# A change to a kernel

A Trainium2 kernel in Tile. Each change is traced through the code before it is run; then its result is given, and at the end why.

## The inputs

From the reference program:

~~~python
D_MODEL = 1024
BATCH = 1
SEQ = 512
DEPTH = 2
N_BRANCH = 4
MIX_W = D_MODEL // N_BRANCH
HEAD_DIM = 64
BLOCK = 128
A_HEADS = MIX_W // HEAD_DIM
A_KV = A_HEADS // 2
WINDOW = 128
B_HEADS = MIX_W // HEAD_DIM
B_KV = B_HEADS // 2
ROPE_THETA = 10000.0
GRID_W = 64
C_VDIM = HEAD_DIM
C_DIM = C_VDIM // 2
C_HEADS = MIX_W // C_VDIM
C_KV = C_HEADS // 2
D_HEADS = 4
D_KDIM = MIX_W // D_HEADS
D_VDIM = MIX_W // D_HEADS
CHUNK = 64
N_META = 16
FRONT = (-N_META) % BLOCK
META_END = FRONT + N_META
N_BUCKETS = 32
MAX_DIST = 128
D_FF = -(-(8 * D_MODEL) // (3 * 256)) * 256
RMS_EPS = 1e-6
MASK_VALUE = -1e30
F_FLOOR = 1e-30
IN_TOTAL = sum(IN_WIDTHS)
DEPTH_2 = 1
CTX_LEN = 256
N_FOURIER_GROUPS = 4
FOURIER_GROUP_DIM = 128
FOURIER_WIDTH = N_FOURIER_GROUPS * FOURIER_GROUP_DIM
DN_HEADS = 8
DN_HEAD_DIM = 128
DN_WIDTH = DN_HEADS * DN_HEAD_DIM
DN_CONV = 3
DN_CHUNK = 64
N_DIR = 2
N_BRANCH_2 = 2
D_FF_2 = 2816
FFN_CONV = 3
NORM_EPS = 1e-6
L2_EPS = 1e-6
OFF_F = 0
def setup_inputs(seed=0):
    out = dict(first_inputs(seed))
    for name, value in second_inputs(seed + 1).items():
        if name != "x":
            out[name + "_2"] = value
    return out
def setup_inputs(seed=0):
    import zlib
    import numpy as np
    out = dict(_drawn_inputs(seed))
    spreads = {}
    factors = {'attn_sink': 8.0,
     'qk_norm_q': 8.0,
     'qk_norm_k': 8.0,
     'ctx_2': 5.516,
     'c_ctx_2': 7.737,
     'b_ada_2': 3.713,
     'norm_pre_mix_2': 7.302,
     'norm_post_mix_2': 21.947,
     'norm_pre_ffn_2': 18.856,
     'norm_post_ffn_2': 33.124,
     'dn_norm_2': 8.0}
    for name, (base, spread) in spreads.items():
        noise = np.random.default_rng([zlib.crc32(name.encode()), seed]).standard_normal(out[name].shape)
        drawn = base * np.exp(spread * noise) if base else spread * noise
        out[name] = __import__('jax').numpy.asarray(drawn.astype(out[name].dtype))
    for name, factor in factors.items():
        out[name] = (out[name] * factor).astype(out[name].dtype)
    return out
~~~

## The kernel

This version passes the check below. Parts that the changes do not touch are left out, as marked.

~~~python
import math
from contextlib import ExitStack
import numpy as np
import concourse.bass as bass
import concourse.tile as tile
from concourse import mybir
from concourse._compat import with_exitstack
from concourse.masks import make_identity
F32 = mybir.dt.float32
F32R = mybir.dt.float32r
I32 = mybir.dt.int32
AF = mybir.ActivationFunctionType
# ... lines 13 to 16 left out
P = 128
D = 1024
KT = D // P
NM = 16
S = 512
T = NM + S
DEPTH = 2
TILES = [(0, NM)] + [(NM + P * i, NM + P * (i + 1)) for i in range(4)]
HALVES = [(0, T // 2), (T // 2, T)]
# ... lines 26 to 31 stand in the diff
DFF = 2816
DN = 128
# ... lines 34 to 38 left out
def shape_constants():
# ... lines 40 to 43 left out
    bucket = (n[:, None] >= steps[None, :]).sum(1) + np.where(rel > 0, 16, 0)
# ... lines 45 to 48 left out
    col = np.concatenate([np.arange(NM), np.tile(np.arange(64), 8)]).astype(np.float32)
    inv = (np.float32(10000.0) ** (-np.arange(0, 32, 2, dtype=np.float32) / np.float32(32))).astype(np.float32)
    ar, ac = row[:, None] * inv[None, :], col[:, None] * inv[None, :]
# ... lines 52 to 88 left out
class Builder:
    def __init__(self, ctx, tc, ins, consts, out, dbg=None, stop=None):
        self.ctx, self.tc, self.nc = ctx, tc, tc.nc
        self.I, self.C, self.out, self.dbg, self.stop = ins, consts, out, dbg or {}, stop
# ... lines 93 to 95 left out
        self.wst = e(tc.tile_pool(name="wst", bufs=3))
        self.wsp = e(tc.tile_pool(name="wsp", bufs=3))
        self.sm = e(tc.tile_pool(name="small", bufs=4))
        self.ps = e(tc.tile_pool(name="ps", bufs=2, space=PSUM))
        self.dr = e(tc.tile_pool(name="dr", bufs=1, space=DRAM))
    def nm(self, s):
        self.n += 1
        return f"{s}_{self.n}"
    def psum(self, tag):
        bufs = {"g": 2, "s": 2, "t": 3, "y": 1}[tag]
        return self.ps.tile([P, 512], F32, tag=tag, bufs=bufs, name=self.nm("ps" + tag))
    def small(self, w, tag="sm", dtype=F32):
        return self.sm.tile([P, w], dtype, tag=f"{tag}{w}", name=self.nm("sm"))
    def dump(self, name, ap, c0=0):
        if name in self.dbg:
            k = ap.shape[1]
            self.nc.sync.dma_start(self.dbg[name].rearrange("p (k n) -> p k n", k=k), ap[:, :, c0:])
# ... lines 113 to 116 left out
    def wload(self, src, kt, ncol, pairs=False):
        st = self.wst.tile([P, 1024], F32, tag="wst", name=self.nm("wst"))
        st = st[:, : kt * ncol].rearrange("p (k n) -> p k n", n=ncol)
        o = 0
        for s in src if isinstance(src, list) else [src]:
            n = s.shape[1]
            if pairs:
                s = s.rearrange("(u k c) n -> u c k n", u=2, k=2)
                for u in range(2):
                    self.nc.sync.dma_start(st[64 * u : 64 * u + 64, :, o : o + n], s[u])
            else:
                self.nc.sync.dma_start(st[:, :, o : o + n], s.rearrange("(k p) n -> p k n", p=P))
            o += n
        hi = self.wsp.tile([P, 1024], F32R, tag="wh", name=self.nm("wh"))
        lo = self.wsp.tile([P, 1024], F32R, tag="wl", name=self.nm("wl"))
        hi = hi[:, : kt * ncol].rearrange("p (k n) -> p k n", n=ncol)
        lo = lo[:, : kt * ncol].rearrange("p (k n) -> p k n", n=ncol)
        self.split(hi, lo, st)
        return hi, lo
# ... lines 136 to 152 left out
    def prep(self):
        nc, I, C = self.nc, self.I, self.C
# ... lines 155 to 183 left out
        with self.tc.tile_pool(name="prep", bufs=4, side="right") as pp:
# ... lines 185 to 195 left out
    def col(self, name, k):
        o = self.off[name] + k
        return self.vec[:, o : o + 1]
    def prep1(self):
        nc, I, C = self.nc, self.I, self.C
# ... lines 201 to 218 left out
    def shear(self, h, y0, y1, n=P):
        t = self.sh[h]
        return bass.AP(t.tensor, t.offset + 640 + y0, [[VW - 1, n], [P * VW, 4], [1, y1 - y0]])
    def load_h(self):
        nc, I, C = self.nc, self.I, self.C
        self.new_h()
        self.hdram = [self.dr.tile([P, KT, T], F32, name=f"hd{l}") for l in range(DEPTH)]
        with self.tc.tile_pool(name="loadh", bufs=1, side="right") as pp:
# ... lines 227 to 255 left out
    def norm_stats(self, h, c0, c1, pool, rb=None):
# ... lines 257 to 275 left out
        nc.vector.tensor_scalar(v[:, cs], v[:, cs], -0.5, 1.5, ALU.mult, ALU.add)
        nc.vector.tensor_mul(rb[:, cs], rb[:, cs], v[:, cs])
        return rb
    def gained(self, h, gname, l, cols):
        nc = self.nc
        c0, c1 = cols
        xh = self.xp.tile([P, KT, T], F32R, tag="xh", name=self.nm("xh"))
        xl = self.xp.tile([P, KT, T], F32R, tag="xl", name=self.nm("xl"))
        for k in range(KT):
            g = self.col(gname, l * KT + k)
            nc.scalar.activation(xh[:, k, c0:c1], h[:, k, c0:c1], AF.Copy, scale=g)
            nc.vector.scalar_tensor_tensor(
                xl[:, k, c0:c1], h[:, k, c0:c1], g, xh[:, k, c0:c1].bitcast(F32), ALU.mult, ALU.subtract
# ... lines 289 to 292 left out
    def fm(self, W, mc, X, chunks, evac, kt=KT, tag="g", rows=P):
        (wh, wl), (xh, xl) = W, X
        for a, b in chunks:
            ps = self.psum(tag)
            self.gemm(
                ps[:rows, : b - a], kt, lambda k: (wh[:, k, mc], wl[:, k, mc]), lambda k: (xh[:, k, a:b], xl[:, k, a:b])
            )
            with self.tc.high_priority(offset=AHEAD):
                evac(ps[:, : b - a], a, b)
    def tblock(self, W, X, rb, pool, meta=True):
        nc = self.nc
        raw = pool.tile([P, T], F32, tag="qkf", bufs=RB, name=self.nm("tbl"))
        self.fm(W, slice(0, P), X, HALVES, lambda ps, a, b: nc.vector.tensor_mul(raw[:, a:b], ps, rb[:, a:b]))
        ps = self.psum("t").rearrange("p (i n) -> p i n", n=P)
# ... lines 307 to 313 left out
    def tmaj(self, ps, Ws, X, a, b, kt=KT):
        xh, xl = X
        o = 0
        for wh, wl in Ws:
            w = wh.shape[2]
            self.gemm(ps[: b - a, o : o + w], kt, lambda k: (xh[:, k, a:b], xl[:, k, a:b]), lambda k: (wh[:, k], wl[:, k]))
            o += w
# ... lines 321 to 326 stand in the diff
        qt = list(enumerate(TILES))[l:]
        qch = HALVES if l == 0 else MAIN
        c0, c1 = qch[0][0], T
# ... lines 330 to 335 stand in the diff
            with self.tc.tile_pool(name=f"norm{l}", bufs=2) as np_:
                rb = self.norm_stats(self.h, 0, T, np_, self.mp.tile([P, T], F32, name="rb"))
                X = self.gained(self.h, "ln_mix", l, (0, T))
# ... lines 339 to 341 left out
            self.yp = pool(es, "y")
            self.merged = pool(es, "merged").tile([P, KT, T], F32, name="merged")
# ... lines 344 to 381 stand in the diff
            for k in range(KT):
                m = self.merged[:, k, c0:c1]
                nc.scalar.activation(mh[:, k, c0:c1], m, AF.Copy, scale=0.5)
                nc.vector.scalar_tensor_tensor(
                    ml[:, k, c0:c1], m, 0.5, mh[:, k, c0:c1].bitcast(F32), ALU.mult, ALU.subtract
# ... lines 387 to 389 left out
            for k in range(KT):
                W = self.wload(I["w_out"][l][:, P * k : P * k + P], KT, P)
                def evac(ps, a, b):
                    nc.vector.tensor_add(self.h[:, k, a:b], self.h[:, k, a:b], ps)
                self.fm(W, slice(0, P), (mh, ml), qch, evac)
        self.dump(f"hm{l}", self.h, c0)
        if self.stop == f"mix{l}":
            return
        self.ffn1(l, qch)
        self.dump(f"h{l + 1}", self.h, c0)
    def new_h(self):
        self.hes = ExitStack()
# ... lines 402 to 408 stand in the diff
    def gate(self, n, k, w, X, rb, qch, g, pool=False):
        nc = self.nc
        o = 2816 + D * n + P * k
        W = self.wload(w[:, o : o + P], KT, P)
        def ev(ps, a, b):
            if pool:
                nc.scalar.copy(g[:, a:b], ps)
                nc.gpsimd.tensor_mul(g[:, a:b], g[:, a:b], rb[:, a:b])
            else:
                nc.vector.tensor_mul(g[:, a:b], ps, rb[:, a:b])
# ... lines 419 to 450 stand in the diff
        self.scanmask = hp.tile([P, T], F32, name="scanmask")
        nc.gpsimd.dma_start(self.scanmask, self.C["scanmask"])
        go = hp.tile([P, 64], F32, name="go")
        self.bcast(go, I["hgrn_out_norm"][l], 64)
        QD = [hp.tile([P, 2, T], F32, name=self.nm("qd")) for _ in range(2)]
        SP = [hp.tile([P, T], F32, name=self.nm("sp")) for _ in range(4)]
        SN = [hp.tile([P, T], F32, name=self.nm("sn")) for _ in range(4)]
        V = hp.tile([P, 5, 256], F32, name="vd")
        G = hp.tile([P, 5, 256], F32, name="gd")
        for i in range(2):
            W = self.wload(w[:, 1536 + P * i : 1664 + P * i], KT, P)
            def ev_q(ps, a, b):
                for h in range(2):
                    r = slice(64 * h, 64 * h + 64)
                    for d in range(2):
                        nc.vector.scalar_tensor_tensor(
                            QD[i][64 * d : 64 * d + 64, h, a:b], ps[r], 0.125, rb[r, a:b], ALU.mult, ALU.mult
                        )
            self.fm(W, slice(0, P), X, HALVES, ev_q)
            for h in (2 * i, 2 * i + 1):
                cols = [w[:, 1792 + 256 * f + 64 * h : 1856 + 256 * f + 64 * h] for f in range(2)]
                W = self.wload(cols, KT, P)
                def ev_z(ps, a, b):
                    z = hp.tile([P, T // 2], F32, tag="z", bufs=2, name=self.nm("z"))
                    nc.vector.tensor_mul(z, ps, rb[:, a:b])
                    nc.scalar.activation(SP[h][:, a:b], z, AF.Sigmoid)
                    nc.scalar.activation(SN[h][:, a:b], z, AF.Sigmoid, scale=-1.0)
                self.fm(W, slice(0, P), X, HALVES, ev_z)
                if l:
                    c, c1 = self.lb[:, h : h + 1], self.lb1[:, h : h + 1]
                    nc.vector.tensor_scalar(SP[h], SP[h], c1, c, ALU.mult, ALU.add)
                    nc.vector.tensor_scalar_mul(SN[h], SN[h], c1)
        for c in range(2):
            cs = slice(P * c, P * c + P)
            ps, ps0 = self.tblock(self.wload(w[:, 2304 + P * c : 2432 + P * c], KT, P), X, rb, hp)
            nc.scalar.copy(V[:, 1:, cs], ps)
            nc.scalar.copy(V[:NM, 0, cs], ps0)
        for c in range(2):
            cs = slice(P * c, P * c + P)
            ps, ps0 = self.tblock(self.wload(w[:, 2560 + P * c : 2688 + P * c], KT, P), X, rb, hp, l == 0)
            for n, i0, k, src in ((P, 1, 4, ps), (NM, 0, 1, ps0))[: 2 - l]:
# ... lines 492 to 495 left out
                v4 = lambda x: x.rearrange("p k (h e) -> p k h e", e=64)
# ... lines 497 to 508 stand in the diff
            o = O[:n, :, 64 * i0 : 64 * (i0 + k)].rearrange("p h (c e) -> p h c e", e=64)
# ... lines 510 to 512 left out
            v, r = (self.small(8, "dv")[:n, : 2 * k] for _ in range(2))
            nc.vector.tensor_reduce(v.rearrange("p (h c) -> p h c", h=2), sq, AX.X, ALU.add)
            nc.vector.tensor_scalar(v, v, 1.0 / 64, EPS, ALU.mult, ALU.add)
            self.rsqrt(r, v, 2 * k)
            nc.vector.tensor_mul(o, o, r.rearrange("p (h c) -> p h c", h=2).unsqueeze(3).to_broadcast([n, 2, k, 64]))
            g = G[:n, i0 : i0 + k, P * p : P * p + P].rearrange("p c (h e) -> p h c e", h=2)
# ... lines 519 to 525 left out
    def hgrn_head(self, l, h, Q2, f, kk, V, hp):
        nc = self.nc
        c0 = 0 if l == 0 else NM
        q = Q2[:, h % 2]
        def tile_(tag, bufs=1, shape=(P, T)):
            return hp.tile(list(shape), F32, tag=tag, bufs=bufs, name=self.nm(tag))
        F_, B_ = slice(0, 64), slice(64, P)
        f1, f2 = tile_("qs", 2), tile_("ks", 2)
# ... lines 534 to 539 left out
        nc.vector.tensor_tensor_scan(b[F_], self.scanmask[F_], f1[F_], 0.0, ALU.mult, ALU.add)
        nc.vector.tensor_tensor_scan(b[B_, ::-1], self.scanmask[B_, ::-1], f1[B_, ::-1], 0.0, ALU.mult, ALU.add)
        acc = tile_("acc", 2, (P, 4, P))
        acc0 = tile_("acc0", 2, (NM, NM))
        def chunk_mm(kt, qt, meta):
            ps = self.psum("s").rearrange("p (c n) -> p c n", c=4)
            for c in range(4):
                s = slice(NM + P * c, NM + P * c + P)
                nc.tensor.matmul(ps[:, c], kt[:, s], qt[:, s], start=True, stop=True)
            ps0 = None
            if meta:
                ps0 = self.psum("s")
                nc.tensor.matmul(ps0[:NM, :NM], kt[:, :NM], qt[:, :NM], start=True, stop=True)
            return ps, ps0
        ps, ps0 = chunk_mm(kk, q, l == 0)
# ... lines 555 to 557 left out
        for lev in range(7):
            m = 1 << lev
            a0 = c0 if m <= 8 else NM
# ... lines 561 to 566 left out
            ev = e[:, a0:T]
            nc.scalar.activation(ev, ev, AF.Abs)
            nc.scalar.activation(ev, ev, AF.Exp, scale=-1.0)
            qs, ks = tile_("qs", 2), tile_("ks", 2)
            nc.gpsimd.memset(qs, 0.0)
            nc.gpsimd.memset(ks, 0.0)
            for rows, hq, hk in ((F_, 1, 0), (B_, 0, 1)):
                ee = vw(e, rows)
                nc.vector.tensor_mul(vw(qs, rows)[:, :, hq], vw(q, rows)[:, :, hq], ee[:, :, hq])
                nc.gpsimd.tensor_mul(vw(ks, rows)[:, :, hk], vw(kk, rows)[:, :, hk], ee[:, :, hk])
            ps, ps0 = chunk_mm(ks, qs, a0 == 0)
# ... lines 578 to 583 stand in the diff
        nc.vector.tensor_sub(k5[B_], b5[B_], b5[B_, :, 0:1].to_broadcast([64, 4, P]))
        nc.vector.tensor_sub(kd[F_, :NM], b[F_, :NM], b[F_, NM - 1 : NM].to_broadcast([64, NM]))
# ... lines 586 to 594 left out
        nc.vector.tensor_mul(b[:, c0:], b[:, c0:], q[:, c0:])
        kt = tile_("kt", 1, (P, 5, P))
        ps = self.psum("t").rearrange("p (c n) -> p c n", c=4)
        for c in range(4):
            nc.tensor.transpose(ps[:, c], k5[:, c], self.ident)
        nc.scalar.copy(kt[:, 1:5], ps)
        ps = self.psum("t")
        nc.tensor.transpose(ps[:NM, :P], kd[:, :NM], self.ident)
        nc.scalar.copy(kt[:NM, 0], ps[:NM, :P])
        st = tile_("st", 2, (P, 5, 64))
        hs = slice(64 * h, 64 * h + 64)
        ps = self.psum("t").rearrange("p (c n) -> p c n", n=64)
        for c in range(5):
            n = NM if c == 0 else P
            nc.tensor.matmul(ps[:, c], kt[:n, c], V[:n, c, hs], start=True, stop=True)
        nc.vector.memset(st[F_, 0], 0.0)
        nc.vector.memset(st[B_, 4], 0.0)
        for c in range(4):
            nc.vector.scalar_tensor_tensor(
                st[F_, c + 1], st[F_, c], dec[F_, c : c + 1], ps[F_, c], ALU.mult, ALU.add
            )
        for c in range(4, 0, -1):
            nc.vector.scalar_tensor_tensor(
                st[B_, c - 1], st[B_, c], dec[B_, c : c + 1], ps[B_, c], ALU.mult, ALU.add
            )
        ps = self.psum("y").rearrange("p (c n) -> p c n", n=64)
        for c in range(5):
# ... lines 622 to 627 left out
            nc.tensor.matmul(ps[:n, c], at, V[:n, c, hs], start=True, stop=False)
# ... lines 629 to 636 left out
    def scores(self, ps, QK, h, a, b, c, d):
        (qh, ql), r = QK, slice(64 * (h // 2), 64 * (h // 2) + 64)
        for i, (x, k) in enumerate(((ql, qh), (qh, ql), (qh, qh))):
            self.nc.tensor.matmul(ps, x[r, h % 2, a:b], k[r, 2, c:d], start=(i == 0), stop=(i == 2))
    def new_qk(self, pool):
        return tuple(pool.tile([P, 3, T], F32R, tag=t, name=self.nm(t)) for t in ("qkh", "qkl"))
    def new_v(self, pool):
        return tuple(pool.tile([P, 5, P], F32R, tag=t, name=self.nm(t)) for t in ("vh", "vl"))
    def put_v(self, V, W, X, rb, tp):
        ps, ps0 = self.tblock(W, X, rb, tp)
        self.split(V[0][:, 1:], V[1][:, 1:], ps)
        self.split(V[0][:NM, 0], V[1][:NM, 0], ps0)
    def pv(self, i, ktiles, V, hp):
# ... lines 650 to 657 left out
        def head(h, p):
# ... lines 659 to 662 left out
            for k, (_, o) in enumerate(rest):
# ... lines 664 to 669 left out
            if j:
                mm = [(v[:, t], x[:, k, :, :n]) for k, (t, _) in enumerate(rest) for v, x in ((V[0], tl), (V[1], th), (V[0], th))]
                mh, ml = (hp.tile([NM, 2, P], F32R, tag=t, bufs=1, name=self.nm(t)) for t in ("pmh", "pml"))
                self.split(mh[:, :, :n], ml[:, :, :n], pm[:NM, h - 1 : h + 1, :n])
                mm += [(v[:NM, 0], x[:, :, :n]) for v, x in ((V[0], ml), (V[1], mh), (V[0], mh))]
# ... lines 675 to 683 stand in the diff
                for g in range(2):
                    r = slice(64 * g, 64 * g + 64)
                    nc.vector.scalar_tensor_tensor(
# ... lines 687 to 700 stand in the diff
        a2 = pool.tile([P, 4, 400], F32, name="biasA2")
        band = pool.tile([P, 384], F32, name="band")
        nc.sync.dma_start(band, self.C["band"])
# ... lines 704 to 709 left out
        if l == 0:
            a0 = pool.tile([NM, 4, 144], F32, name="biasA0")
# ... lines 712 to 724 stand in the diff
                0: ([(0, 144)], bA[0]),
                1: ([(0, 272)], bA[1]),
                2: ([(0, 400)], bA[2]),
                3: ([(0, 16), (144, 528)], bA[2]),
                4: ([(0, 16), (272, 528)], bA[2]),
            }[i]
            nk = sum(d - c for c, d in keys)
            first = {0: 1, 1: 1, 2: 1, 3: 2, 4: 3}[i]
            kt = [(0, 0)] + [(first + j, NM + P * j) for j in range((nk - NM) // P)]
            head, end = self.pv(i, kt, V, hp)
            for h in range(4):
                ps = self.psum("s")
                o = 0
                for c, d in keys:
                    self.scores(ps[:n, o : o + d - c], QK, h, a, b, c, d)
                    o += d - c
                p = hp.tile([P, 400], F32, tag="pa", bufs=5, name=self.nm("pa"))
                m, s, z = (self.small(1, "nm")[:n] for _ in range(3))
                nc.vector.tensor_tensor_reduce(
                    p[:n, :nk], ps[:n, :nk], bias[:n, h, :nk], 1.0, sink[:n, h : h + 1], ALU.add, ALU.max, m
                )
                nc.vector.tensor_scalar_mul(m, m, -1.0)
                nc.scalar.activation(z, sink[:n, h : h + 1], AF.Exp, bias=m)
                nc.scalar.activation(p[:n, :nk], p[:n, :nk], AF.Exp, bias=m, accum_out=s)
                nc.vector.tensor_add(z, z, s)
# ... lines 750 to 760 stand in the diff
        self.bcast(gq[:, 0], I["qk_norm_q"][l], 64)
        self.bcast(gq[:, 1], I["qk_norm_k"][l], 64)
        nc.vector.tensor_scalar_mul(gq[:, 0], gq[:, 0], 0.125)
        xs = tp.tile([P, 3, 5, 2, 64], F32, name=self.nm("bx"))
        for j in range(3):
            ps, ps0 = self.tblock(self.wload(w[:, 512 + P * j : 640 + P * j], KT, P), X, rb, tp)
            for n, i0, k, src in ((P, 1, 4, ps), (NM, 0, 1, ps0)):
                ti = slice(i0, i0 + k)
                t = tp.tile([P, 4, 2, 64], F32, tag="bt", bufs=3, name=self.nm("bt"))[:n, :k]
                x = tp.tile([P, 4, 2, 64], F32, tag="bt", bufs=3, name=self.nm("bt"))[:n, :k]
                src = (src if i0 else src.unsqueeze(1)).rearrange("p k (h c) -> p k h c", c=64)
                nc.scalar.activation(t, src, AF.Square)
                v, f = (self.small(8, "bv")[:n, : 2 * k] for _ in range(2))
                v2, f2 = (u.rearrange("p (k h) -> p k h", h=2) for u in (v, f))
                nc.vector.tensor_reduce(v2, t, AX.X, ALU.add)
                nc.vector.tensor_scalar(v, v, 1.0 / 64, EPS, ALU.mult, ALU.add)
                self.rsqrt(f, v, 2 * k)
                nc.vector.tensor_mul(x, src, f2.unsqueeze(3).to_broadcast([n, k, 2, 64]))
                nc.vector.tensor_mul(x, x, gq[:n, j // 2].unsqueeze(1).unsqueeze(1).to_broadcast([n, k, 2, 64]))
                tab = lambda c: rope[:n, ti, c].unsqueeze(2).to_broadcast([n, k, 2, 64])
                nc.vector.tensor_mul(t, x, tab(1))
                nc.vector.tensor_mul(x, x, tab(0))
# ... lines 783 to 788 stand in the diff
                for i in range(k):
                    x = xs[:n, g, i0 + i].rearrange("p h c -> p (h c)")
# ... lines 791 to 802 stand in the diff
            for h in range(4):
                m2 = self.small(2, "m2")
                pp = []
                for e, (c, d) in enumerate(HALVES):
                    ps = self.psum("s")
                    self.scores(ps[:n, : d - c], QK, h, a, b, c, d)
                    nc.vector.tensor_reduce(m2[:n, e : e + 1], ps[:n, : d - c], AX.X, ALU.max, negate=True)
                    pp.append(ps)
                m, s = self.small(1, "nm")[:n], self.small(2, "s2")[:n]
                nc.vector.tensor_tensor(m, m2[:n, 0:1], m2[:n, 1:2], ALU.min)
                p = hp.tile([P, T], F32, tag="pb", bufs=5, name=self.nm("pb"))
                for e, (c, d) in enumerate(HALVES):
                    nc.scalar.activation(p[:n, c:d], pp[e][:n, : d - c], AF.Exp, bias=m, accum_out=s[:, e : e + 1])
                z = self.small(1, "nm")[:n]
                nc.vector.tensor_add(z, s[:, 0:1], s[:, 1:2])
# ... lines 818 to 825 stand in the diff
        ks = kp.tile([P, 4, T], F32R, name=self.nm("ksc"))
        qs = kp.tile([P, 8, T], F32R, name=self.nm("qsc"))
        for j in range(4):
            r = slice(32 * j, 32 * j + 32)
            self.stack(qs[:, 2 * j : 2 * j + 2], [(32 * i, x[r, 0:2]) for i, x in enumerate((hi, hi, lo, lo))])
            self.stack(ks[:, j], [(32 * i, x[r, 2]) for i, x in enumerate((hi, lo, hi, lo))])
        QS = [qs[:, 2 * (2 * (h // 2) + c) + h % 2] for h in range(4) for c in range(2)]
        KS = [ks[:, j] for j in range(4)]
# ... lines 834 to 840 stand in the diff
        lp = hp.tile([P, 4, 32], F32, name="lamp")
# ... lines 842 to 849 left out
        nc.vector.tensor_scalar_add(nlam, nlam, -lam_init)
# ... lines 851 to 857 stand in the diff
            for h in range(4):
                pc = []
                z = self.small(2, "z2")[:n]
                for c in range(2):
                    p = hp.tile([P, T], F32, tag="pc", bufs=5, name=self.nm("pc"))
# ... lines 863 to 884 left out
                nc.vector.tensor_mul(z[:, 1:2], z[:, 1:2], nlam[:n])
# ... lines 886 to 891 stand in the diff
            ps = self.psum("t")
            for j in range(2):
                nc.tensor.transpose(ps[:n, P * j : P * j + P], yf[:, j, :n], self.ident)
            yp = ps[:n, :256].rearrange("p (h c) -> p h c", c=64)
            yt = hp.tile([P, 4, 64], F32, tag="yt", bufs=2, name=self.nm("yt"))
            nc.scalar.activation(yt[:n], yp, AF.Square)
            v, r = (self.small(4, "cv")[:n] for _ in range(2))
            nc.vector.tensor_reduce(v, yt[:n], AX.X, ALU.add)
            nc.vector.tensor_scalar(v, v, 1.0 / 64, EPS, ALU.mult, ALU.add)
            self.rsqrt(r, v, 4)
            nc.vector.tensor_mul(yt[:n], yp, r.unsqueeze(2).to_broadcast([n, 4, 64]))
            nc.vector.tensor_mul(yt[:n], yt[:n], sg[:n].unsqueeze(1).to_broadcast([n, 4, 64]))
            ps = self.psum("t").rearrange("p (g n) -> p g n", g=4)
            for j in range(2):
                nc.tensor.transpose(
# ... lines 907 to 913 stand in the diff
        tiles = TILES if c0 == 0 else TILES[1:]
# ... lines 915 to 917 left out
        with ExitStack() as es:
            self.xp = es.enter_context(self.tc.tile_pool(name=f"xf{l}", bufs=1))
            ap = es.enter_context(self.tc.tile_pool(name=f"act{l}", bufs=2))
            X = self.gained(self.h, "ln_ffn", l, (c0, T))
            rb = self.norm_stats(self.h, c0, T, ap)
            for j0, j1 in ((0, 8), (8, 16), (16, 22)):
                acts = []
                for j in range(j0, j1):
                    cs = slice(P * j, P * j + P)
                    WG = self.wload(I["w_ffn_gate"][l][:, cs], KT, P)
                    WU = self.wload(I["w_ffn_up"][l][:, cs], KT, P)
# ... lines 929 to 931 left out
                    def ev_g(ps, a, b):
# ... lines 933 to 936 left out
                        nc.vector.scalar_tensor_tensor(t, s, 1.0, t, ALU.add, ALU.mult)
                        nc.vector.tensor_mul(g[:, a:b], t, rb[:, a:b])
                    def ev_u(ps, a, b):
                        nc.vector.scalar_tensor_tensor(g[:, a:b], ps, 0.5, g[:, a:b], ALU.mult, ALU.mult)
                        self.split(ah[:, a:b], al[:, a:b], g[:, a:b])
                    mc = slice(0, P)
                    self.fm(WG, mc, X, qch, ev_g)
                    self.fm(WU, mc, X, qch, ev_u)
# ... lines 945 to 948 left out
                for m in range(KT):
                    nk = j1 - j0
                    W = self.wload(I["w_ffn_down"][l][P * j0 : P * j1, P * m : P * m + P], nk, P)
                    for a, b in qch:
                        ps = self.psum("g")
                        self.gemm(
                            ps[:, : b - a],
                            nk,
                            lambda k: (W[0][:, k], W[1][:, k]),
# ... lines 958 to 960 left out
    def block1(self):
        with ExitStack() as es:
# ... lines 963 to 972 left out
            with self.tc.tile_pool(name="fin1", bufs=2) as fp:
# ... lines 974 to 982 left out
    def prep2(self):
        nc, C = self.nc, self.C
# ... lines 985 to 1059 left out
    def conv_silu(self, ps, mt, n, pool, out=None):
# ... lines 1061 to 1063 left out
        nc.scalar.activation(t, ps, AF.Copy, scale=w[1])
# ... lines 1065 to 1071 left out
    def qkv(self, X, n, with_q, st, pool):
        nc, I = self.nc, self.I
        w = I["w_in_2"][0]
        nch = n // P
        for sec in ((0, 1, 2) if with_q else (1, 2)):
            if sec < 2:
                stats = self.psum("y").rearrange("p (c h) -> p c h", c=nch)[:, :, :8]
            for h in range(8):
                o = 512 + 1024 * sec + P * h
                W = self.wload(w[:, o : o + P], KT, P)
                def ev(ps, a, b):
                    if sec < 2:
                        dst = self.conv_silu(ps, 8 * sec + h, n, pool, st["kq"][sec][:, h])
                        sq = pool.tile([P, n], F32, tag="csq", bufs=2, name=self.nm("csq"))
                        nc.scalar.activation(sq, dst, AF.Square)
                        for c in range(nch):
                            nc.tensor.matmul(
                                stats[:, c, h : h + 1], sq[:, P * c : P * c + P], self.ones[:, 0:1], start=True, stop=True
                            )
                    else:
                        self.to_tokens(self.conv_silu(ps, 16 + h, n, pool), st["vt"], h, nch, pool)
# ... lines 1093 to 1105 left out
        ps = self.psum("t").rearrange("p (c d) -> p c d", d=P)
# ... lines 1107 to 1114 left out
    def token_gates(self, X, n, st, pool):
        nc, I = self.nc, self.I
        C = n // P
        W = self.wload(I["w_in_2"][0][:, 4608:4640], KT, 32)
        raw = pool.tile([32, n], F32, tag="tg", name=self.nm("tg"))
        self.fm(W, slice(0, 32), X, [(0, n)], lambda ps, a, b: nc.scalar.copy(raw, ps[:32]), rows=32)
        ps = self.psum("t")
        for c in range(C):
            nc.tensor.transpose(ps[:, 32 * c : 32 * c + 32], raw[:, P * c : P * c + P], self.ident[:32, :32])
        ps = ps[:, : 32 * C].rearrange("p (c u) -> p c u", u=32)
        new = lambda t: pool.tile([P, C, 16], F32, tag=t, name=self.nm(t))
# ... lines 1126 to 1143 left out
        ps = self.psum("t")
# ... lines 1145 to 1155 left out
    def group(self, d, c, g, st, S4, O, first, pool):
        nc = self.nc
        H = 4
# ... lines 1159 to 1162 left out
        def tl(tag, bufs=GB):
# ... lines 1164 to 1173 left out
        col = lambda x: x.unsqueeze(2).to_broadcast([P, H, P])
        flat = lambda x: x.rearrange("h t -> (h t)").partition_broadcast(P)
        E, A, R = tl("E"), tl("A"), tl("R")
# ... lines 1177 to 1202 left out
        uc, yc = sm("uc"), sm("yc")
# ... lines 1204 to 1214 left out
        Y, X, U, V = tl("Y"), tl("X"), tl("U", 2), tl("V")
# ... lines 1216 to 1220 left out
        ps = bank("t")
# ... lines 1222 to 1231 left out
        ps, pm = bank("t"), V[:, :, :64]
# ... lines 1233 to 1235 left out
        ps = bank("t")
# ... lines 1237 to 1240 left out
        ps = pair(kT, S4, "s")
# ... lines 1242 to 1244 left out
        ps = pair(Y, R, "s")
# ... lines 1246 to 1257 left out
        ps = pair(V, X, "s")
        for h in range(H):
            nc.vector.scalar_tensor_tensor(S4[:, h], S4[:, h], egl[:, h : h + 1], ps[:, h], ALU.mult, ALU.add)
    def stream(self, n, with_q, pool, name):
# ... lines 1262 to 1266 left out
        st["kt"] = self.dr.tile([P, nch, 8, P], F32, name=name + "kt")
# ... lines 1268 to 1273 left out
    def block2(self):
        nc, I = self.nc, self.I
# ... lines 1276 to 1279 left out
        with ExitStack() as es:
            e = es.enter_context
            sp = e(tc.tile_pool(name="state", bufs=1))
# ... lines 1283 to 1285 left out
            with ExitStack() as cs:
                pool = cs.enter_context(tc.tile_pool(name="ctx", bufs=1))
                st = self.stream(256, False, pool, "c")
                with tc.tile_pool(name="ctxp", bufs=1) as pp:
# ... lines 1290 to 1305 left out
                with tc.tile_pool(name="ctxg", bufs=1) as gp:
# ... lines 1307 to 1321 left out
            with ExitStack() as cs:
# ... lines 1323 to 1325 left out
                with tc.tile_pool(name="xn", bufs=1) as pp:
# ... lines 1327 to 1330 left out
                X = (xh, xl)
# ... lines 1332 to 1335 left out
                with tc.tile_pool(name="cvp", bufs=1) as pp:
# ... lines 1337 to 1340 left out
                fp = cs.enter_context(tc.tile_pool(name="fill", bufs=1))
                with tc.tile_pool(name="grp", bufs=1) as gp:
# ... lines 1343 to 1352 left out
    def fill(self, X, zd, g1d, pool, i):
        nc = self.nc
        w = self.I["w_in_2"][0]
        for base, dst, silu in ((3584, zd, True), (4640 + D, g1d, False)):
            for j in range(2):
                o = base + 256 * i + P * j
                W = self.wload(w[:, o : o + P], KT, P)
                def ev(ps, a, b):
                    t = pool.tile([P, S], F32, tag="fl", name=self.nm("fl"))
                    nc.scalar.activation(t, ps, AF.Sigmoid)
                    if silu:
                        nc.vector.tensor_mul(t, t, ps)
                    nc.sync.dma_start(dst[:, 2 * i + j], t)
                self.fm(W, slice(0, P), X, [(0, S)], ev)
    def fourier(self, X, md, es):
        nc, I = self.nc, self.I
# ... lines 1369 to 1376 left out
        for j in range(4):
            W = self.wload(w[:, P * j : P * j + P], KT, P)
# ... lines 1379 to 1383 left out
                st = self.wst.tile([P, 2, S], F32, tag="wst", name=self.nm("wst"))
# ... lines 1385 to 1387 left out
        yh = pool.tile([P, 4, S], F32R, name="yfh")
        yl = pool.tile([P, 4, S], F32R, name="yfl")
# ... lines 1390 to 1403 left out
        for k in range(KT):
            W = self.wload(w[:, 4640 + P * k : 4640 + P * k + P], KT, P)
            F = self.wload(I["w_fourier_2"][0][:, P * k : P * k + P], 4, P)
            gate = pool.tile([P, S], F32, tag="gate", bufs=2, name=self.nm("gate"))
# ... lines 1408 to 1415 left out
    def finish_mix(self, O, st, zd, g1d, md, es):
        nc, I, tc = self.nc, self.I, self.tc
# ... lines 1418 to 1421 left out
        with ExitStack() as fs:
# ... lines 1423 to 1450 left out
            for k in range(KT):
                W = self.wload(I["w_dn_2"][0][:, P * k : P * k + P], KT, P)
# ... lines 1453 to 1456 left out
                def ev(ps, a, b):
                    nc.vector.tensor_mul(g, g, ps)
                    nc.vector.tensor_add(m, m, g)
                    self.split(mh[:, k], ml[:, k], m)
# ... lines 1461 to 1464 left out
            for k in range(KT):
                W = self.wload(I["w_out_2"][0][:, P * k : P * k + P], KT, P)
# ... lines 1467 to 1474 left out
        rb = self.norm_stats(y, 0, S, pool)
# ... lines 1476 to 1478 left out
    def ffn2(self, x3):
        nc, I, tc = self.nc, self.I, self.tc
        XT = [(P * i, P * i + P) for i in range(4)]
        with ExitStack() as es:
# ... lines 1483 to 1488 left out
            for j0, j1 in ((0, 8), (8, 16), (16, 22)):
# ... lines 1490 to 1520 left out
                for m in range(KT):
                    nk = j1 - j0
                    W = self.wload(I["w_down_2"][0][P * j0 : P * j1, P * m : P * m + P], nk, P)
# ... lines 1524 to 1538 left out
def build(ctx, tc, ins, consts, out, dbg=None, stop=None):
    b = Builder(ctx, tc, ins, consts, out, dbg, stop)
    if stop == "ctx":
        b.prep()
        b.mods_start()
        with tc.tile_pool(name="ada", bufs=1) as ap:
# ... lines 1545 to 1575 left out
~~~

## The check

Each version is built for the chip and then run in the instruction-level simulator with its race detector on. The run must end, and the outputs must be finite and agree with the reference within bounds. A version can fail by a data race, a semaphore race, a deadlock, NaN or inf, wrong values, a read of memory that it has not written, or a refusal by the build. The simulator fills memory that was never written with NaN and refuses most reads of bytes that still belong to an earlier tile. Tile gives a tile its slot at its first write; tiles of one tag take their slots in the order in which the code first writes them, while other ready work may be reordered; a deadlock over slots is found when the kernel is built.

## Change 1, to the kernel above

~~~diff
--- before.py
+++ after.py
@@ -26,6 +26,7 @@
 MAIN = [(NM, T)]
 AHEAD = 1500
 PB = 1
+NG = 4
 RB = 2
 GB = 4
 ALLKEYS = [(i, a) for i, (a, b) in enumerate(TILES)]
@@ -321,6 +322,19 @@
     def vsplit(self, vh, vl, ps, r):
         self.nc.scalar.activation(vh, ps, AF.Copy, scale=r)
         self.nc.vector.scalar_tensor_tensor(vl, ps, r, vh.bitcast(F32), ALU.mult, ALU.subtract)
+    def weave(self, main, n, fill):
+        total = sum(k for _, k in fill)
+        it = (x for g, _ in fill for x in g)
+        done = 0
+        for m in range(1, n + 1):
+            next(main)
+            while done * n < m * total:
+                next(it, None)
+                done += 1
+        for _ in main:
+            pass
+        for _ in it:
+            pass
     def layer(self, l):
         nc, I = self.nc, self.I
         w = I["w_in"][l]
@@ -330,6 +344,7 @@
         def pool(es, name, **kw):
             return es.enter_context(self.tc.tile_pool(name=f"{name}{l}", bufs=1, **kw))
         right = {"side": "right"}
+        heads = 4 * len(qt)
         with ExitStack() as es:
             self.mp = pool(es, "mix")
             self.xp = pool(es, "x")
@@ -344,38 +359,63 @@
             vp = pool(es, "v")
             qes = es.enter_context(ExitStack())
             qp = pool(qes, "qk")
-            gate = lambda n, k, g, pool=False: self.gate(n, k, w, X, rb, qch, g, pool)
+            gates = [[None] * KT for _ in range(3)] + [[self.merged[:, k] for k in range(KT)]]
+            def gate(n, ks):
+                for k in ks:
+                    if n < 3:
+                        gates[n][k] = self.gp.tile([P, T], F32, tag="gate", bufs=NG, name=self.nm("gate"))
+                    self.gate(n, k, w, X, rb, qch, gates[n][k], n == 3)
+                    yield
+            def merge(n, y):
+                for k in range(KT):
+                    if n < 3 and k + NG < KT:
+                        yield from gate(n, [k + NG])
+                    self.merge(l, n, k, y, qch, gates[n][k])
+                    yield
             with ExitStack() as bs:
                 hp = pool(bs, "hgrn", **right)
-                y = self.branch_d(l, w, X, rb, hp)
-                A = self.proj_fm(w, X, rb, 0, 0.125, qp, vp, hp)
-                for k in range(KT):
-                    gate(3, k, self.merged[:, k], True)
-            self.dump(f"yd{l}", y[0].bitcast(F32), c0)
+                A = self.new_qk(qp), self.new_v(vp)
+                yd = self.new_y()
+                D = self.proj_d(l, w, X, rb, hp)
+                self.weave(
+                    self.branch_d(l, D, yd, hp), 4 * 7, [(self.proj_fm(w, X, rb, 0, 0.125, A, hp), 4), (gate(3, range(KT)), KT)]
+                )
+            self.dump(f"yd{l}", yd[0].bitcast(F32), c0)
             with ExitStack() as gs:
                 self.gp = pool(gs, "gate", **right)
-                self.merge(l, 3, y, qch, [self.merged[:, k] for k in range(KT)])
                 with ExitStack() as ks:
                     kp = pool(ks, "qkb", **right)
+                    B = self.new_qk(kp), self.new_v(kp)
                     with ExitStack() as bs:
                         tp, hp = pool(bs, "pb", **right), pool(bs, "atta", **right)
-                        y = self.branch_a(l, A, qt, hp)
-                        self.dump(f"ya{l}", y[0].bitcast(F32), c0)
-                        B = self.proj_b(l, w, X, rb, kp, tp)
-                        self.merge(l, 0, y, qch, None, gate)
+                        ya = self.new_y()
+                        self.weave(
+                            self.branch_a(l, A, qt, ya, hp),
+                            heads,
+                            [(merge(3, yd), KT), (self.proj_b(l, w, X, rb, B, tp), 7), (gate(0, range(NG)), NG)],
+                        )
+                        self.dump(f"ya{l}", ya[0].bitcast(F32), c0)
                     with ExitStack() as bs:
                         tp, hp = pool(bs, "pc", **right), pool(bs, "attb", **right)
-                        y = self.branch_b(l, B, qt, hp)
-                        self.dump(f"yb{l}", y[0].bitcast(F32), c0)
-                        C = self.proj_fm(w, X, rb, 1024, 32.0**-0.5, qp, vp, tp)
-                        self.merge(l, 1, y, qch, None, gate)
+                        yb = self.new_y()
+                        C = self.new_qk(qp), self.new_v(vp)
+                        self.weave(
+                            self.branch_b(l, B, qt, yb, hp),
+                            heads,
+                            [(self.proj_fm(w, X, rb, 1024, 32.0**-0.5, C, tp), 4), (merge(0, ya), 2 * KT - NG), (gate(1, range(NG)), NG)],
+                        )
+                        self.dump(f"yb{l}", yb[0].bitcast(F32), c0)
                 kp = pool(gs, "stc", **right)
                 C = self.stack_c(l, C, kp)
                 qes.close()
                 hp = pool(gs, "attc", **right)
-                y = self.branch_c(l, C, qt, hp)
-                self.dump(f"yc{l}", y[0].bitcast(F32), c0)
-                self.merge(l, 2, y, qch, None, gate)
+                yc = self.new_y()
+                self.weave(
+                    self.branch_c(l, C, qt, yc, hp), heads, [(merge(1, yb), 2 * KT - NG), (gate(2, range(NG)), NG)]
+                )
+                self.dump(f"yc{l}", yc[0].bitcast(F32), c0)
+                for _ in merge(2, yc):
+                    pass
             self.dump(f"mg{l}", self.merged, c0)
             mh = self.xp.tile([P, KT, T], F32R, tag="xh", name=self.nm("mh"))
             ml = self.xp.tile([P, KT, T], F32R, tag="xl", name=self.nm("ml"))
@@ -402,7 +442,7 @@
         hp = self.hes.enter_context(self.tc.tile_pool(name=self.nm("h"), bufs=1, side="right"))
         self.h = hp.tile([P, KT, T], F32, name=self.nm("h"))
     def new_y(self):
-        return tuple(self.yp.tile([P, 2, T], F32R, tag=t, name=self.nm(t)) for t in ("yh", "yl"))
+        return tuple(self.yp.tile([P, 2, T], F32R, tag=t, bufs=2, name=self.nm(t)) for t in ("yh", "yl"))
     def put_y(self, y, parts, a, b):
         for r, ps in parts:
             self.split(y[0][r, :, a:b], y[1][r, :, a:b], ps)
@@ -419,32 +459,20 @@
         self.fm(W, slice(0, P), X, qch, ev)
         c0 = qch[0][0]
         nc.scalar.activation(g[:, c0:], g[:, c0:], AF.Tanh, scale=0.5)
-    def merge(self, l, n, y, qch, gates, gate=None):
+    def merge(self, l, n, k, y, qch, gate):
         nc, I = self.nc, self.I
-        ahead = 6
-        first = gates is not None
-        if not first:
-            gates = [None] * KT
-            def new(k):
-                gates[k] = self.gp.tile([P, T], F32, tag="gate", bufs=ahead, name=self.nm("gate"))
-                gate(n, k, gates[k])
-            for k in range(ahead):
-                new(k)
-        for k in range(KT):
-            if k % 4 == 0:
-                wb = I["w_branch"][l, n][:, P * k : P * k + 512]
-                W = self.wload(wb, 2, 512, pairs=(n < 3))
-            def ev(ps, a, b):
-                m, g = self.merged[:, k, a:b], gates[k][:, a:b]
-                if first:
-                    nc.vector.scalar_tensor_tensor(m, g, 1.0, ps, ALU.add, ALU.mult)
-                else:
-                    nc.vector.scalar_tensor_tensor(g, g, 1.0, ps, ALU.add, ALU.mult)
-                    nc.vector.tensor_add(m, m, g)
-            self.fm(W, slice(P * (k % 4), P * (k % 4) + P), y, qch, ev, kt=2)
-            if not first and k + ahead < KT:
-                new(k + ahead)
-    def branch_d(self, l, w, X, rb, hp):
+        if k % 4 == 0:
+            wb = I["w_branch"][l, n][:, P * k : P * k + 512]
+            self.wbr = self.wload(wb, 2, 512, pairs=(n < 3))
+        def ev(ps, a, b):
+            m, g = self.merged[:, k, a:b], gate[:, a:b]
+            if n == 3:
+                nc.vector.scalar_tensor_tensor(m, g, 1.0, ps, ALU.add, ALU.mult)
+            else:
+                nc.vector.scalar_tensor_tensor(g, g, 1.0, ps, ALU.add, ALU.mult)
+                nc.vector.tensor_add(m, m, g)
+        self.fm(self.wbr, slice(P * (k % 4), P * (k % 4) + P), y, qch, ev, kt=2)
+    def proj_d(self, l, w, X, rb, hp):
         nc, I = self.nc, self.I
         self.levels = hp.tile([P, 7, P], I32, name="levels")
         nc.gpsimd.dma_start(self.levels.rearrange("p a b -> p (a b)"), self.C["levels"])
@@ -497,12 +525,13 @@
                 nc.gpsimd.tensor_mul(
                     v4(G[:n, i0 : i0 + k, cs]), v4(t), go[:n].unsqueeze(1).unsqueeze(1).to_broadcast([n, k, 2, 64])
                 )
-        y = self.new_y()
+        return QD, SP, SN, V, G
+    def branch_d(self, l, args, y, hp):
+        QD, SP, SN, V, G = args
         for p in range(2):
             for h in (2 * p, 2 * p + 1):
-                self.hgrn_head(l, h, QD[p], SP[h], SN[h], V, hp)
+                yield from self.hgrn_head(l, h, QD[p], SP[h], SN[h], V, hp)
             self.hgrn_out(l, p, QD[p], G, y, hp)
-        return y
     def hgrn_out(self, l, p, O, G, y, hp):
         nc = self.nc
         for n, i0, k in ((P, 1, 4), (NM, 0, 1))[: 2 - l]:
@@ -578,6 +607,7 @@
             nc.vector.copy_predicated(acc, self.levels[:, lev].unsqueeze(1).to_broadcast([P, 4, P]), ps)
             if a0 == 0:
                 nc.vector.copy_predicated(acc0, self.levels[:NM, lev, :NM], ps0[:NM, :NM])
+            yield
         kd = tile_("kd")
         b5, k5 = (x[:, NM:].rearrange("p (c m) -> p c m", m=P) for x in (b, kd))
         nc.vector.tensor_sub(k5[F_], b5[F_], b5[F_, :, P - 1 : P].to_broadcast([64, 4, P]))
@@ -675,9 +705,9 @@
                 for q, (v, x) in enumerate(mm):
                     nc.tensor.matmul(y[:, 2 * u : 2 * u + 2, :n], v, x, start=(q == 0), stop=(q == len(mm) - 1))
         return head, [(slice(64 * u, 64 * u + 64), y[64 * u : 64 * u + 64, 2 * u : 2 * u + 2, :n]) for u in range(2)]
-    def proj_fm(self, w, X, rb, col, qscale, qp, vp, tp):
-        nc = self.nc
-        QK, V = self.new_qk(qp), self.new_v(vp)
+    def proj_fm(self, w, X, rb, col, qscale, out, tp):
+        nc = self.nc
+        QK, V = out
         raw = [tp.tile([P, T], F32, tag="qkf", bufs=RB, name=self.nm("qkf")) for _ in range(2)]
         for i in range(2):
             def ev(ps, a, b):
@@ -687,14 +717,16 @@
                         raw[g][64 * i : 64 * i + 64, a:b], ps[r], qscale, rb[r, a:b], ALU.mult, ALU.mult
                     )
             self.fm(self.wload(w[:, col + P * i : col + P * i + P], KT, P), slice(0, P), X, HALVES, ev)
+            yield
         raw.append(tp.tile([P, T], F32, tag="qkf", bufs=RB, name=self.nm("qkf")))
         W = self.wload(w[:, col + 256 : col + 384], KT, P)
         for g in range(3):
             if g == 2:
                 self.fm(W, slice(0, P), X, HALVES, lambda ps, a, b: nc.vector.tensor_mul(raw[2][:, a:b], ps, rb[:, a:b]))
             self.split(QK[0][:, g], QK[1][:, g], raw[g])
+        yield
         self.put_v(V, self.wload(w[:, col + 384 : col + 512], KT, P), X, rb, tp)
-        return QK, V
+        yield
     def bias_a(self, l, pool):
         nc = self.nc
         a1 = pool.tile([P, 4, 272], F32, name="biasA1")
@@ -712,13 +744,12 @@
             nc.gpsimd.tensor_copy(a0[:, :, 16:], a1[:NM, :, 32:160])
             nc.sync.dma_start(a0[:, :, :16], self.shear(0, 0, 16, NM))
         return a0, a1, a2
-    def branch_a(self, l, A, qt, hp):
+    def branch_a(self, l, A, qt, y, hp):
         nc, I = self.nc, self.I
         QK, V = A
         bA = self.bias_a(l, hp)
         sink = hp.tile([P, 4], F32, name="sink")
         self.bcast(sink, I["attn_sink"][l], 4)
-        y = self.new_y()
         for i, (a, b) in qt:
             n = b - a
             keys, bias = {
@@ -750,11 +781,12 @@
                 nc.vector.reciprocal(z, z)
                 nc.vector.tensor_scalar_mul(p[:n, :nk], p[:n, :nk], z)
                 head(h, p)
-            self.put_y(y, end, a, b)
-        return y
-    def proj_b(self, l, w, X, rb, kp, tp):
+                if h == 3:
+                    self.put_y(y, end, a, b)
+                yield
+    def proj_b(self, l, w, X, rb, out, tp):
         nc, I = self.nc, self.I
-        QK, V = self.new_qk(kp), self.new_v(kp)
+        QK, V = out
         rope = tp.tile([P, 5, 2, 64], F32, name="rope")
         nc.gpsimd.dma_start(rope.rearrange("p a b c -> p (a b c)"), self.C["rope"])
         gq = tp.tile([P, 2, 64], F32, name="gq")
@@ -783,6 +815,7 @@
                 o = xs[:n, 2, ti] if j == 2 else xs[:n, :2, ti, j].rearrange("p h k c -> p k h c")
                 o, x, t = (u.rearrange("p k h (g two c) -> p k h g two c", two=2, c=16) for u in (o, x, t))
                 nc.vector.tensor_add(o, x, t[:, :, :, :, ::-1])
+            yield
         for g in range(3):
             for n, i0, k in ((P, 1, 4), (NM, 0, 1)):
                 pt = self.psum("t")
@@ -791,12 +824,12 @@
                     nc.tensor.transpose(pt[:, n * i : n * i + n], x, self.ident[:n, :n])
                 cs = slice(NM, T) if i0 else slice(0, NM)
                 self.split(QK[0][:, g, cs], QK[1][:, g, cs], pt[:, : n * k])
+            yield
         self.put_v(V, self.wload(w[:, 896:1024], KT, P), X, rb, tp)
-        return QK, V
-    def branch_b(self, l, B, qt, hp):
+        yield
+    def branch_b(self, l, B, qt, y, hp):
         nc, I = self.nc, self.I
         QK, V = B
-        y = self.new_y()
         for i, (a, b) in qt:
             n = b - a
             head, end = self.pv(i, ALLKEYS, V, hp)
@@ -818,8 +851,9 @@
                 nc.vector.reciprocal(z, z)
                 nc.vector.tensor_scalar_mul(p[:n], p[:n], z)
                 head(h, p)
-            self.put_y(y, end, a, b)
-        return y
+                if h == 3:
+                    self.put_y(y, end, a, b)
+                yield
     def stack_c(self, l, C, kp):
         nc, I = self.nc, self.I
         (hi, lo), V = C
@@ -834,7 +868,7 @@
         bias = kp.tile([P, 4, SW], F32, name="biasC")
         nc.sync.dma_start(bias, self.shear(4, -YOFF, SW - YOFF))
         return QS, KS, V, bias
-    def branch_c(self, l, C, qt, hp):
+    def branch_c(self, l, C, qt, y, hp):
         nc, I = self.nc, self.I
         QS, KS, V, bias = C
         lam_init = 0.8 - 0.6 * math.exp(-0.3 * l)
@@ -851,7 +885,6 @@
         sg = hp.tile([P, 64], F32, name="subg")
         self.bcast(sg, I["diff_subnorm"][l], 64)
         nc.vector.tensor_scalar_mul(sg, sg, 1.0 - lam_init)
-        y = self.new_y()
         for i, (a, b) in qt:
             n = b - a
             head, end = self.pv(i, ALLKEYS, V, hp)
@@ -886,6 +919,8 @@
                 nc.vector.tensor_scalar_mul(pc[1][:n], pc[1][:n], z[:, 1:2])
                 nc.vector.scalar_tensor_tensor(pc[0][:n], pc[0][:n], z[:, 0:1], pc[1][:n], ALU.mult, ALU.add)
                 head(h, pc[0])
+                if h < 3:
+                    yield
             yf = hp.tile([P, 2, P], F32, tag="yf", bufs=1, name=self.nm("yf"))
             for r, src in end:
                 nc.scalar.copy(yf[r, :, :n], src)
@@ -907,7 +942,7 @@
                     ps[:, j, :n], yt[:n, 2 * j : 2 * j + 2].rearrange("p h c -> p (h c)"), self.ident[:n, :n]
                 )
             self.put_y(y, [(slice(0, P), ps[:, :2, :n])], a, b)
-        return y
+            yield
     def ffn1(self, l, qch):
         nc, I = self.nc, self.I
         c0 = qch[0][0]
~~~

### Trace

1. Hunks in order.
- Constant `NG = 4`.
- `weave`: pulls from a main generator and a list of fill generators. No buffers.
- `layer`: `gates` table, generators `gate` and `merge`. Tag "gate" in `self.gp` gets `bufs=NG`; `merge` asks for gate `k + NG` and then calls `self.merge` for `k`. `qkh/qkl`, `vh/vl` and `yh/yl` tiles are created by the caller.
- `new_y`: `bufs=2`.
- `self.merge`: one `k` per call, weight pair kept in `self.wbr`.
- `branch_d` is split into `proj_d` and a generator; `hgrn_head` yields once per level.
- `proj_fm`, `proj_b`, `branch_a/b/c` become generators writing into given tiles. PSUM tags stay "g", "s", "t", "y".

2. Do the yield counts agree with the counts given to `weave`? `hgrn_head` yields 7 times and there are 4 heads, which gives `4 * 7`. `proj_fm` yields twice in its `i` loop and two times more: 4. `proj_b` yields 3 + 3 + 1 = 7. `merge(3, ...)` yields 8. `merge(0, ya)` yields 8 plus one for each `k` with `k + 4 < 8`, which is 4, so 12 = `2 * KT - NG`. `branch_a`, `branch_b` and `branch_c` yield 4 per query tile, which is `heads`. `next(main)` is called exactly n times without StopIteration, and `for _ in main: pass` runs the tail, `hgrn_out` of the last pair included. The counts close.

3. Is any name read before it is bound? `self.gp` is set before `gate(0, ...)` is first advanced; the first weave uses only `gate(3, ...)`, and `if n < 3` skips `self.gp` there. `gates[3][k]` is `self.merged[:, k]`. `merge(0, ya)` reads `gates[0][0..3]`, made in the weave of `branch_a`. `self.wbr` is set at k = 0 and k = 4. `D = self.proj_d(...)` makes `D` local to `layer`; the printed lines of `layer` use no other `D`, and the `gate` method's `D * n` is in another function. Closed for the printed lines.

4. Does the y pair survive? `yd` is read by `merge(3, yd)` while `branch_a` writes `ya`: two slots. `yb` needs a third allocation, so it takes the slot of `yd`, whose last reader came in the previous weave. `yc` takes the slot of `ya`, last read in `merge(0, ya)` in the weave before. Closed by `bufs=2`.

5. `C = self.new_qk(qp), self.new_v(vp)` reuses the single slots of A. The last reader of A is `branch_a`, traced earlier, so the first write in `proj_fm` waits for it and nothing in `branch_b` reads A. Closed. B lies in `kp`, a pool opened before the weave and open through `branch_b`.

6. Tag "gate" with four slots. For layer 0, `qch = HALVES`, so every `fm` of a gate or a merge runs two chunks of 264 columns, each with its own tile of `self.psum("g")`, and `bufs` for "g" is 2.
The weave of `branch_a` ends with `(gate(0, range(NG)), NG)`: gates 0, 1, 2, 3 are written and hold all four slots. None has been read by a merge yet.

7. First trip of `merge(0, ya)` in the weave of `branch_b`, k = 0: `n < 3 and 0 + 4 < 8`, so `yield from gate(n, [k + NG])` is traced first. It makes a fifth tile and calls `self.gate`, whose `fm` does:
- chunk 0: psum g tile A, gemm, then `nc.vector.tensor_mul(g[:, a:b], ps, rb[:, a:b])`, the first write of gate 4;
- chunk 1: psum g tile B, gemm, the same kind of write.

Only then comes `self.merge(l, n, 0, ...)`, with psum g tiles C and D, whose `ev` reads gate 0 in `scalar_tensor_tensor(g, g, 1.0, ps, ...)` and `tensor_add(m, m, g)`.

8. Question: can the scheduler run merge 0 ahead of gate 4 to free a slot? Gate 4 gets its slot at its first write, and that needs the release of gate 0, 1, 2 or 3. Gate 0 is released only after both evacuations of merge 0; gates 1 to 3 only after later merges. Merge 0 needs psum g tiles C and D. Tiles of one tag are first written in code order, so A and B come before C. A and B together fill the two "g" slots. A is released after its evacuation, which is gate 4's write, and B likewise after writing gate 4's second half.
So the cycle is: gate 4's slot waits for merge 0's evacuation; that waits for psum C; C waits for release of A or B; each of those waits for gate 4's slot. Nothing outside the cycle frees a slot: no other tile of tag "gate" is live, and every "g" tile before A is evacuated into buffers other than gates 4 and up.
Reordering other work cannot break it, nor can `high_priority(offset=AHEAD)`, since the resources themselves are exhausted.

9. Did the old code have the same order? In it, `new(k + ahead)` followed `self.fm(...)` of merge k, so merge k's two "g" tiles preceded the next gate's and the release came without needing the new tile. The order is reversed here, and this is the difference that matters.

10. Layer 1 for comparison: `qch = MAIN` has one chunk, so gate 4 holds one "g" slot and merge 0 can take the other. There the order would get through; layer 0 comes first, however, and is traced in the same build.

11. Remaining places, briefly. `merge(3, yd)` uses no gate slot, so the weave of `branch_a` does not meet this cycle. Fill work uses psum "g" and "t" while main uses "s", "t" and "y"; fill generators are drained one after another, so `self.wbr` holds one of three "wh"/"wl" slots while the other wloads rotate over the rest. No raw race appears, since all order comes from Tile's dependencies. Space: gate falls by 2 × 2112 B and y grows by 2 × 4224 B per partition, a net 4224 B; the total cannot be formed from the printed lines.

12. Weighing: the only certain fault is the slot cycle of step 8, met in layer 0 at k = 0 of `merge(0, ya)` on every schedule. A space refusal is only possible. The forecast is a deadlock over slots, found by the build.

Verdict before the run: it deadlocks (chance of passing: 4 in 100).

### Result

The version deadlocked.

~~~text
DeadlockException: Deadlock detected!
Tile gate_810_4660 (needed by I-4692, InstTensorTensor from kernel.py::458) is waiting for a slot of tag 'gate' of pool 'gate0' (bufs=4); all of that tag's slots are held by gate_666_3820, gate_682_3908, gate_696_4005, gate_710_4091.
Tile psg_829_4775 (needed by I-4776, InstMatmult from kernel.py::142) is waiting for a slot of tag 'g' of pool 'ps' (bufs=2); all of that tag's slots are held by psg_814_4667, psg_815_4693.
Tile wh_901_5147 (needed by I-5149, InstTensorCopy from kernel.py::116) is waiting for a slot of tag 'wh' of pool 'wsp' (bufs=3); all of that tag's slots are held by wh_827_4771, wh_843_4827, wh_873_4990.
Tile wst_999_5659 (needed by I-5660, InstDMACopy from kernel.py::129) is waiting for a slot of tag 'wst' of pool 'wst' (bufs=3); all of that tag's slots are held by wst_900_5145, wst_929_5307, wst_983_5551.
Tile yh_1038_5967 (needed by I-6337, InstTensorCopy from kernel.py::116) is waiting for a slot of tag 'yh' of pool 'y0' (bufs=2); all of that tag's slots are held by yh_425_2728, yh_724_4200.
Tile pst_1221_6737 (needed by I-6738, InstMatmult from kernel.py::694) is waiting for a slot of tag 't' of pool 'ps' (bufs=3); all of that tag's slots are held by pst_1124_6334, pst_1201_6642, pst_1209_6708.
Tile pmh_1271_6915 (needed by I-6917, InstTensorCopy from kernel.py::116) is waiting for a slot of tag 'pmh' of pool 'attc0' (bufs=1); all of that tag's slots are held by pmh_1238_6799.
Tile pc_1292_6994 (needed by I-6998, InstCustomDveAnt from kernel.py::903) is waiting for a slot of tag 'pc' of pool 'attc0' (bufs=5); all of that tag's slots are held by pc_1211_6710, pc_1227_6765, pc_1241_6819, pc_1260_6881, pc_1287_6983.
Tile pss_1305_7040 (needed by I-7041, InstMatmult from kernel.py::899) is waiting for a slot of tag 's' of pool 'ps' (bufs=2); all of that tag's slots are held by pss_1294_6996, pss_1295_6999.
[cut]
~~~

## Trying a fix

Step 8 found this fault: gate_810_4660 waits while gate_666, gate_682, gate_696 and gate_710 hold the four "gate" slots, and psg_829_4775 waits while psg_814_4667 and psg_815_4693 hold both "g" slots. Generator `merge` must trace each merge before gate `k + NG`.

~~~diff
--- before.py
+++ after.py
@@ -369,7 +369,7 @@
             def merge(n, y):
                 for k in range(KT):
+                    self.merge(l, n, k, y, qch, gates[n][k])
                     if n < 3 and k + NG < KT:
                         yield from gate(n, [k + NG])
-                    self.merge(l, n, k, y, qch, gates[n][k])
                     yield
             with ExitStack() as bs:
~~~

Merge 0 now takes its two "g" tiles before gate 4 asks for any, so gate 0 is released without needing gate 4. The same generator serves n = 0, 1 and 2, and `merge(0, ya)` still yields 12 times. `self.wbr` is held across gate loads, but two other "wh"/"wl" slots rotate. The remaining risks are a second cycle between fill and main over "t", hidden until now, and SBUF space from the doubled y pair; neither shows in the printed lines. Chance of passing: 86 in 100.

The patched version passed the check.

The run confirms that reading gate k before gate `k + NG` is asked for removes the deadlock, and that space and the y pair fit; the patched version was not run on a chip. The patch cures the fault for the check and keeps the weave. It gives up even spacing: for k below 4, merge k and gate `k + NG` share one fill step and the next step traces nothing. Moving the last `yield` of the loop to straight after `self.merge(...)` would mend that and keep the count at 12; a further `yield` there would make it 20 and leave the empty step.

## Why change 1 failed

The rule that decides is the check's own: a tile gets its slot at its first write, and tiles of one tag are first written in code order. The slot counts come from `NG = 4` and `"g": 2`. Before the change, `new(k + ahead)` stood after `self.fm`, so each merge read its gate and freed that slot before the next gate asked for one.

On a chip. The build stops while the instructions are being ordered, so no program exists and nothing reaches a chip.

The trace in hindsight. Steps 6 to 9 decided it, and they hold. The recounts hold too: 28, 7, 12 and 8 yields, and a net growth of 4224 B. The result fits step 4: yh_425 is likely from ya and yh_724 from yb, with yc waiting behind them. Part of step 11, the PSUM tags of `pv`, rests on left-out lines, as does the reach of step 3, which limits itself to the printed ones. Step 10, that layer 1 would get through in the failing order, was not run. The possible space refusal of step 12 is settled by the patched version, which has the same pools and passed.

To carry over. When a producer of a rotating tile is moved ahead of the consumer that frees a slot, count both the tile's slots and the PSUM slots the producer holds while it waits, and check that the consumer can still get its own PSUM slot.
